# A change to a kernel

A Trainium2 kernel in raw Bass. Each change is traced through the code before it is run; then its result is given, and at the end why.

## The inputs

From the reference program:

~~~python
D_MODEL = 1024
BATCH = 1
SEQ = 512
DEPTH = 2
CHUNK = 64
N_A_LAYERS = DEPTH // 2
N_B_LAYERS = DEPTH - N_A_LAYERS
RWKV_HEAD = 64
RWKV_HEADS = D_MODEL // RWKV_HEAD
DECAY_LORA = 64
A_LORA = 64
GATE_LORA = 160
LNX_EPS = 64e-5
DA_HEAD_DIM = 64
DA_HEADS = D_MODEL // (2 * DA_HEAD_DIM)
DA_V_DIM = 2 * DA_HEAD_DIM
ROPE_DIM = DA_HEAD_DIM // 4
ROPE_THETA = 500000.0
Q_BLOCK = 128
SUBLN_EPS = 1e-5
D_FF = ((8 * D_MODEL + 3 * 256 - 1) // (3 * 256)) * 256
NORM_EPS = 1e-6
MIX_WIDTH = D_MODEL
BRANCH = MIX_WIDTH // 2
GLA_HEADS = 4
GLA_DK = BRANCH // 2 // GLA_HEADS
GLA_DV = BRANCH // GLA_HEADS
GLA_RANK = 16
GLA_TAU = 16.0
GLA_CHUNK = 64
SGU_GROUPS = 4
SGU_CHUNK = 128
SGU_CH = BRANCH // SGU_GROUPS
RET_HEADS = 4
RET_DK = BRANCH // 2 // RET_HEADS
RET_DV = BRANCH // RET_HEADS
RET_CHUNK = 128
ROPE_BASE = 10000.0
POOL_WINDOWS = (2, 4, 8, 16)
POOL_CH = BRANCH // len(POOL_WINDOWS)
DN_ALPHA = (2 * DEPTH) ** 0.25
DN_BETA = (8 * DEPTH) ** -0.25
LN_EPS = 1e-5
def setup_inputs(seed=0):
    out = dict(first_inputs(seed))
    for name, value in second_inputs(seed + 1).items():
        if name != "x":
            out[name + "_2"] = value
    return out
def setup_inputs(seed=0):
    import zlib
    import numpy as np
    out = dict(_drawn_inputs(seed))
    spreads = {}
    factors = {'rw_w1': 3.249,
     'rw_w2': 3.244,
     'rw_lnx_w': 3.751,
     'kv_g': 3.315,
     'k_norm_g': 5.156,
     'da_q_norm_g': 4.976,
     'da_lam_q2': 3.169,
     'da_subln_g': 5.336,
     'l0_b_a_2': 8.0,
     'l0_gla_norm_g_2': 3.67,
     'l0_sgu_ln_g_2': 8.0,
     'l0_sgu_ln_b_2': 31.238,
     'l0_b_s_2': 3.28,
     'l1_ret_norm_g_2': 3.806,
     'l1_pool_scale_2': 8.0,
     'l1_ln_b_2': 2.806}
    for name, (base, spread) in spreads.items():
        noise = np.random.default_rng([zlib.crc32(name.encode()), seed]).standard_normal(out[name].shape)
        drawn = base * np.exp(spread * noise) if base else spread * noise
        out[name] = __import__('jax').numpy.asarray(drawn.astype(out[name].dtype))
    for name, factor in factors.items():
        out[name] = (out[name] * factor).astype(out[name].dtype)
    return out
~~~

## The kernel

This version passes the check below. Parts that the changes do not touch are left out, as marked.

~~~python
from contextlib import ExitStack
import numpy as np
import concourse.bass as bass
from concourse import mybir
F32 = mybir.dt.float32
F32R = mybir.dt.float32r
BF16 = mybir.dt.bfloat16
I32 = mybir.dt.int32
ALU = mybir.AluOpType
ACT = mybir.ActivationFunctionType
AX = mybir.AxisListType
P = 128
S = 512
D = 1024
KT = D // P
TT = S // P
# ... lines 17 to 19 left out
CH = 64
# ... lines 21 to 29 left out
CORE_MASKS = ("incl", "strict", "four_t", "four_n", "eye", "lv2", "lv3", "lv4", "lv5")
# ... lines 31 to 37 left out
def host_constants():
# ... lines 39 to 86 left out
    lv = np.stack(masks, 1).astype(np.float32)
    keep = np.ones((P, S), np.float32)
    keep[:, ::CH] = 0.0
    inv = 500000.0 ** (-np.arange(0, 16, 2, dtype=np.float32) / np.float32(16))
# ... lines 91 to 180 left out
def slot_end(n):
    s = PL.last_step_of_slot[n]
    name, at, cnt, ks = PL.steps[s]
# ... lines 184 to 190 left out
        self.order = []
        self.info = {}
        self.n = {"A": 0, "D": 0}
        self.before = {}
        self.user = {}
    def add(self, key, banks, eng):
        banks = (banks,) if isinstance(banks, int) else tuple(banks)
        self.n[eng] += 1
        self.info[key] = (banks, eng, len(self.order), self.n[eng])
        self.before[key] = [self.user[b] for b in banks if b in self.user]
        for b in banks:
            self.user[b] = ("job", key)
        self.order.append(key)
# ... lines 204 to 225 left out
for _t in range(TT):
# ... lines 227 to 230 left out
    for _at, _what in ((10, ("ks", _t + 1)), (11, ("ru", _t)), (13, ("ro", _t))):
        if _what != ("ks", TT):
# ... lines 233 to 237 left out
UNITS = ((0, 0), (1, 1), (0, 1), (1, 0))
NLV = 5
def tt_half(lv, q, r):
# ... lines 241 to 286 stand in the diff
    for k in range(KT):
        j.add(("xt", k), 4 + k % 2, "A")
# ... lines 289 to 291 left out
        j.step(n)
    j.add(("ksq",), 4, "A")
# ... lines 294 to 331 stand in the diff
    j.add(("gvar",), 5, "A")
    for k in range(KT):
# ... lines 334 to 386 left out
        for what, i in EVEN_AT.get(n, ()):
# ... lines 388 to 409 left out
        for what, i in ODD_AT.get(n, ()):
# ... lines 411 to 447 left out
def build(nc, t, out):
    JB = make_jobs()
    ctx = ExitStack()
    with ctx:
# ... lines 452 to 454 left out
        def size(shape, dt):
            n = 2 if dt == BF16 else 4
            for s in shape[1:]:
                n *= s
            return (n + 31) // 32 * 32
# ... lines 460 to 466 left out
        def sem(name):
            return ctx.enter_context(nc.semaphore(name))
# ... lines 469 to 485 left out
        def here(offset):
            spot = [offset]
            def alloc(name, shape, dt=F32):
                r = at(name, shape, dt, spot[0])
                spot[0] += size(shape, dt)
                return r
            alloc.spot = spot
            return alloc
        a_ = here(arena)
# ... lines 495 to 497 left out
        lamr = a_("lamr", [1, 256])
        lamp = a_("lamp", [1, 128])
# ... lines 500 to 505 stand in the diff
        sgf = a_("sgf", [P, 2, S])
        keep = a_("keep", [P, S])
        pchunk = a_("pchunk", [P, KT, NCH])
        mid_hi = a_("mid_hi", [P, S], F32R)
        mid_lo = a_("mid_lo", [P, S], F32R)
# ... lines 511 to 517 stand in the diff
        b_ = here(x_at + size([P, KT, S], F32))
        btok = b_("btok", [P, D])
        ktok = b_("ktok", [P, D])
# ... lines 521 to 528 stand in the diff
        AV = b_("AV", [P, 2, KT, CH])
        b_ = here(raw_at)
        tmp = b_("tmp", [P, 8, S])
        b_ = here(raw_at)
        At = b_("At", [P, 2, KT, CH])
        Lm = [b_(f"Lm{i}", [P, 2, KT, CH]) for i in range(2)]
        Ak = b_("Ak", [P, 2, KT, CH])
        b_ = here(arena + size([P, KT, S + 1], F32))
        sg_hi = b_("sg_hi", [P, 2, S], F32R)
# ... lines 538 to 542 left out
        b_ = here(arena + size([P, KT, S + 1], F32) + 2 * size([P, KT, S], F32))
        pt8 = b_("pt8", [P, 8, S])
        a_ = here(arena)
# ... lines 546 to 548 left out
        a_ = here(arena)
# ... lines 550 to 560 left out
        a_ = here(arena)
# ... lines 562 to 580 left out
        b_ = here((end - 5 * size([P, S], F32)) // 32 * 32)
# ... lines 582 to 586 left out
        a_ = here(arena)
# ... lines 588 to 592 left out
        PAD = max(POOL_WINDOWS)
# ... lines 594 to 604 left out
        a_ = here(arena)
        ost = a_("ost", [P, TT, D])
        psum = ctx.enter_context(nc.psum_tensor("psum", [P, 8, S], F32))
# ... lines 608 to 618 left out
        job_done = sem("job_done")
        job_a, job_d = sem("job_a"), sem("job_d")
# ... lines 621 to 631 left out
        kn_f, kn_h, kn_l = sem("kn_f"), sem("kn_h"), sem("kn_l")
        at_ready = sem("at_ready")
# ... lines 634 to 639 stand in the diff
        ff_gate, ff_hi, ff_lo = sem("ff_gate"), sem("ff_hi"), sem("ff_lo")
        out_sem = sem("out_sem")
# ... lines 642 to 661 left out
        def bank(i, n=S):
            return psum[:, i, 0:n]
        def job_banks(key):
            return JB.info[key][0]
        def wait_done(eng, key):
            eng.wait_ge(job_done, JB.info[key][2] + 1)
        def wait_job(eng, key):
            _, who, _, n = JB.info[key]
            eng.wait_ge(job_a if who == "A" else job_d, n)
# ... lines 671 to 675 left out
        def wait_banks(eng, key):
            for kind, what in JB.before[key]:
                if kind == "job":
                    wait_job(eng, what)
                else:
                    wait_step(eng, what)
# ... lines 682 to 685 left out
        def c_(name, n=P, o=0):
            return cst[:, CST[name] + o:CST[name] + o + n]
# ... lines 688 to 693 left out
        def halves(h):
            return slice(64 * h, 64 * h + 64)
        def blocks(ap):
# ... lines 697 to 705 stand in the diff
            return at - NORM_AT.index(at) + k + 1
        block = ctx.enter_context(nc.Block())
        @block.sync
        def _(sp):
            def weight_src(n):
# ... lines 711 to 721 left out
                if name in square:
                    src = square[name][:, 256 * i:256 * i + 256].rearrange("(k p) c -> p k c", p=P)
                    return [(w3[:, 0:4, :], src[:, 0:4, :]), (w3[:, 4:8, :], src[:, 4:8, :])]
                if name in inner:
                    w, c0 = inner[name]
                    src = t[w][:, c0 + 256 * i:c0 + 256 * i + 256].rearrange("(k p) c -> p k c", p=P)
# ... lines 728 to 740 left out
            def fill(n):
                if n >= 2:
                    sp.wait_ge(lo_ready, n - 1)
                for dst, src in weight_src(n):
                    sp.dma_start(dst, src).then_inc(raw_full[n % 2], 16)
# ... lines 746 to 748 left out
            def fill_ffn(layer):
                n0 = PL.first_slot[f"gu{layer}"]
                src = t["ffn_w_gu"][layer].rearrange("(k p) (g c) -> p k g c", p=P, g=2)
                with sp.Fori(0, FT // 2) as i:
                    for j in range(2):
                        sp.wait_ge(lo_ready, n0 + j - 1 + 2 * i)
                        d3 = wv(weight_raw[(n0 + j) % 2])
                        for g in range(2):
                            sp.dma_start(d3[:, :, P * g:P * g + P],
                                         src[:, :, g, bass.ds(256 * i + 128 * j, 128)]).then_inc(
# ... lines 759 to 761 left out
                with sp.Fori(0, 2) as i:
                    for j in range(6):
                        sp.wait_ge(lo_ready, n0 + j - 1 + 6 * i)
                        ks = 8 if j % 3 < 2 else 6
# ... lines 766 to 777 left out
            for i, rows in enumerate((ROWS_A, ROWS_B)):
                r = 0
                for name, n in rows:
                    src = t[name]
                    if name in ("k_norm_g", "da_q_norm_g"):
                        src = src if len(src.shape) == 1 else src[0]
# ... lines 784 to 825 left out
            sp.dma_start(posi[:, :], t["positions_2"].to_broadcast([P, S])).then_inc(pos_in, 16)
# ... lines 827 to 838 left out
        def _(pool):
# ... lines 840 to 844 left out
            def low(n, dyn=0):
# ... lines 846 to 868 left out
            for k in range(KT):
# ... lines 870 to 873 left out
                pool.tensor_tensor(rf[:, k, :], rf[:, k, :], tmp[:, 4 + k % 2, :], ALU.mult).then_inc(prep_p, 1)
# ... lines 875 to 877 left out
                ins = pool.memset(state[i][:, :, :], 0.0)
# ... lines 879 to 895 stand in the diff
            low_product("o")
# ... lines 897 to 914 left out
            for g in range(4):
                if g >= 1:
                    pool.wait_ge(win_d, g)
                src = opp[:, g, :]
                for i in range(g + 1):
# ... lines 920 to 925 left out
                    src = dst
# ... lines 927 to 931 left out
        def _(act):
# ... lines 933 to 937 left out
            def ffn(layer):
                s0, n0 = PL.first[f"gu{layer}"], PL.first_slot[f"gu{layer}"]
                with act.Fori(0, FT // 2) as i:
                    for j in range(2):
# ... lines 942 to 945 left out
                        act.activation(hb_hi[:, bass.ds(2 * i + j, 1), :], xf[:, j:j + 1, :],
                                       ACT.Copy).then_inc(ff_hi, 1)
# ... lines 948 to 951 left out
            def high(n, raw_dyn=0, k_dyn=0):
# ... lines 953 to 962 left out
            def empty(key, out_, func=ACT.Copy, **kw):
                wait_done(act, key)
                act.activation(out_, bank(job_banks(key)[0]), func, **kw).then_inc(job_a, 1)
# ... lines 966 to 1046 left out
            act.activation(pv[:, :], psum[:, 7, 0:P + NROWS_B], ACT.Copy).then_inc(job_a, 1)
            high(0)
            act.wait_ge(heads_in, 16)
            act.activation(heads_r[:, :], heads_f[:, :], ACT.Copy).then_inc(heads_ready, 1)
# ... lines 1051 to 1065 left out
            act.activation(midf[64:128, :], psum[64:128, step_banks(s)[0], :], ACT.Copy).then_inc(step_a, 1)
            wait_step(act, s)
            act.activation(mid_hi[64:128, :], midf[64:128, :], ACT.Copy).then_inc(mid_h, 1)
# ... lines 1069 to 1072 left out
            act.activation(mid_hi[0:64, :], midf[0:64, :], ACT.Copy).then_inc(mid_h, 1)
# ... lines 1074 to 1083 left out
            for k in range(KT):
                if k >= 2:
                    act.wait_ge(prep_pe, 2 * (k - 2) + 1)
                act.activation(tmp[:, k % 2, :], kf[:, k, :], ACT.Square, scale=pcol("rw_k_k", k)).then_inc(prep_a, 1)
                act.activation(u0[:, k, :], kf[:, k, :], ACT.Copy, scale=pcol("rw_k_k", k)).then_inc(prep_a, 1)
# ... lines 1089 to 1100 left out
            act.activation(rn, psum[0:16, 4, :], ACT.Sqrt).then_inc(job_a, 1)
            act.wait_ge(kn_f, 1)
            act.activation(mid_hi[0:16, :], rn, ACT.Copy).then_inc(kn_h, 1)
            wait_done(act, ("bonus",))
            act.activation(rt[0:16, :], psum[0:16, 5, :], ACT.Copy).then_inc(job_a, 1)
# ... lines 1106 to 1148 stand in the diff
                                       bank(job_banks(key)[0]).rearrange("p (k c) -> p k c", k=KT),
                                       ACT.Copy).then_inc(job_a, 1)
            act.activation(sg_hi[:, 0, :], sgf[:, 0, :], ACT.Copy)
            act.activation(sg_hi[96:128, 1, :], sgf[96:128, 1, :], ACT.Copy)
            act.activation(bon_hi[:, :], rt[0:16, :], ACT.Copy).then_inc(sg_h, 1)
            high(PL.first_slot["g2"])
            high(PL.first_slot["g2"] + 1)
# ... lines 1156 to 1161 left out
            act.activation(rn, psum[0:16, 5, :], ACT.Sqrt, bias=cst[0:16, C_EPSL:C_EPSL + 1],
                           scale=1.0 / HN).then_inc(job_a, 1)
            act.wait_ge(kn_f, 2)
            act.activation(gn_hi[:, :], rn, ACT.Copy).then_inc(kn_h, 1)
# ... lines 1166 to 1182 left out
            act.activation(col[:, 0:2], psum[:, 7, 0:2], ACT.Exp).then_inc(job_a, 1)
# ... lines 1184 to 1188 left out
            def att_part(w, n):
                for what, k in ATT_AT.get(n, ()):
# ... lines 1191 to 1198 left out
                    elif what == "root":
                        key = ("hsq", w)
                        wait_done(act, key)
                        act.activation(rth[:, :], psum[0:16, job_banks(key)[0], :], ACT.Sqrt,
                                       bias=cst[0:16, C_EPS6:C_EPS6 + 1], scale=1.0 / HN).then_inc(job_a, 1)
                    elif what == "inv":
                        act.wait_ge(kn_f, 3 + at // 8)
                        act.activation(n_hi[:, :], rth[:, :], ACT.Copy).then_inc(kn_h, 1)
# ... lines 1207 to 1358 left out
        def _(dve):
# ... lines 1360 to 1486 left out
            for k in range(KT):
# ... lines 1488 to 1498 left out
                dve.scalar_tensor_tensor(out=tmp[:, 2 + k % 2, :], in0=rf[:, k, :], scalar=pcol("rw_r_k", k),
                                         in1=kf[:, k, :], op0=ALU.mult, op1=ALU.mult).then_inc(prep_d, 1)
                dve.wait_ge(prep_a, 5 * k + 4)
                dve.wait_ge(prep_d, 6 * k + 4)
                dve.tensor_tensor(kf[:, k, :], kf[:, k, :], tmp[:, 6 + k % 2, :], ALU.mult).then_inc(prep_d, 1)
                dve.tensor_tensor(af[:, k, :], af[:, k, :], tmp[:, 6 + k % 2, :], ALU.mult).then_inc(prep_d, 1)
# ... lines 1505 to 1511 left out
            for k in range(KT):
                wait_done(dve, ("kinv", k))
                dve.tensor_tensor(u0[:, k, :], u0[:, k, :], bank(job_banks(("kinv", k))[0]),
                                  ALU.mult).then_inc(job_d, 1)
                wait_job(dve, ("kinv", k))
                link(dve.tensor_tensor(af[:, k, :], af[:, k, :], u0[:, k, :], ALU.mult))
                ins = dve.scalar_tensor_tensor(out=u0[:, k, :], in0=u0[:, k, :], scalar=-1.0, in1=h_sb[:, k, 0:S],
                                               op0=ALU.mult, op1=ALU.mult)
                ins.then_inc(at_ready, 1)
# ... lines 1521 to 1569 stand in the diff
                        wait_job(dve, key)
                        dve.tensor_tensor(new[:, :, :], new[:, :, :], pchunk[:, :, n:n + 1].to_broadcast([P, KT, CH]),
# ... lines 1572 to 1576 left out
            for k in range(KT):
                key = ("gmean", k)
                wait_done(dve, key)
                dve.tensor_tensor(h_sb[:, k, 1:S + 1], h_sb[:, k, 1:S + 1], bank(job_banks(key)[0]),
                                  ALU.subtract).then_inc(job_d, 1)
# ... lines 1582 to 1586 left out
            for k in range(KT):
                key = ("grstd", k)
                wait_done(dve, key)
                dve.tensor_tensor(h_sb[:, k, 1:S + 1], h_sb[:, k, 1:S + 1], bank(job_banks(key)[0]),
                                  ALU.mult).then_inc(job_d, 1)
# ... lines 1592 to 1594 left out
                dve.tensor_tensor(pt8[:, 4 + k % 2, :], pt8[:, 4 + k % 2, :], bank(job_banks(key)[0]),
                                  ALU.mult).then_inc(job_d, 1)
# ... lines 1597 to 1630 left out
            dve.tensor_copy(col[:, 24:28], bank(job_banks(("rtT",))[0], TT)).then_inc(job_d, 1)
# ... lines 1632 to 1801 left out
            def odd_part(n):
                for what, i in ODD_AT.get(n, ()):
# ... lines 1804 to 1845 left out
                    elif what == "win":
                        w = POOL_WINDOWS[i]
                        dve.wait_ge(win_p, i + 1)
                        src = psh[:, i % 2, PAD:PAD + S]
# ... lines 1850 to 1884 left out
        def _(pe):
            order = [0]
            def begin(key):
                assert JB.order[order[0]] == key, (JB.order[order[0]], key)
                order[0] += 1
                wait_banks(pe, key)
                return job_banks(key)[0]
# ... lines 1892 to 1899 left out
            def features(s, v=None, xh=None, xl=None, m_count=2, cols=None, dyn=0, check=True,
                         tile_ready=None, parts=None):
                name, at, n_slots, ks = PL.steps[s]
# ... lines 1903 to 1934 left out
            def tokens(s, v=None, parts=None):
                name, at, n_slots, ks = PL.steps[s]
# ... lines 1937 to 2008 left out
            order[0] += 2
# ... lines 2010 to 2013 left out
                two(bank(b), heads_r[:, P * k:P * k + P], (mid_hi[0:16, :], mid_lo[0:16, :])).then_inc(job_done, 1)
# ... lines 2015 to 2022 stand in the diff
                return ins
            def tok(tt, r):
                return slice(P * tt + CH * r, P * tt + CH * r + CH)
            def pairs(key, tt, left, right, half):
                b = begin((key, tt))
                product64(lambda q, r, k: psum[halves(half(q, r)), b + q, CH * k:CH * k + CH],
                          lambda q, r, k: left[halves(q), k, tok(tt, r)],
# ... lines 2030 to 2080 stand in the diff
                        product64(lambda q, r, k: psum[halves(q), b + r, CH * k:CH * k + CH],
# ... lines 2082 to 2094 stand in the diff
                            pe.wait_ge(s_new, n)
                        b = begin(("X", n))
                        wait_banks(pe, ("Y", n))
                        y = job_banks(("Y", n))[0]
                        def read(q, k):
                            pe.matmul(psum[halves(q), y, CH * k:CH * k + CH], old[halves(q), k, :], rf[halves(q), k, ck],
                                      start=k == 0, stop=False, skip_group_check=True)
                        def give(q, k):
                            return pe.matmul(psum[halves(q), b, CH * k:CH * k + CH], u0[halves(q), k, ck],
                                             old[halves(q), k, :], start=True, stop=True, skip_group_check=True)
# ... lines 2105 to 2109 left out
                            ins = give(0, k)
                        ins.then_inc(job_done, 1)
# ... lines 2112 to 2154 stand in the diff
                pe.wait_ge(gn_q, k + 1)
                pe.matmul(psum[0:16, 5, :], c_("sel64", 16, 16 * k), pt8[:, k % 2, :], start=k == 0,
                          stop=k == KT - 1).then_inc(gn_pe if k < KT - 1 else job_done, 1)
            wait_job(pe, ("Y", NCH - 1))
            for k in range(KT):
                b = begin(("gmean", k))
                pe.matmul(bank(b), c_("blkmean"), h_sb[:, k, 1:S + 1], start=True, stop=True).then_inc(job_done, 1)
# ... lines 2162 to 2204 left out
            def att_part(w, src, n):
                for what, k in ATT_AT.get(n, ()):
# ... lines 2207 to 2220 left out
                    elif what == "rot":
                        wait_job(pe, ("hinv", w, k))
                        b = begin(("rot", w, k))
                        pe.matmul(bank(b), c_("rot1"), src[:, k, :], start=True, stop=True).then_inc(job_done, 1)
# ... lines 2225 to 2474 left out
~~~

## The check

Each version is built for the chip and then run in the instruction-level simulator with its race detector on. The run must end, and the outputs must be finite and agree with the reference within bounds. A version can fail by a data race, a semaphore race, a deadlock, NaN or inf, wrong values, a read of memory that it has not written, or a refusal by the build. The simulator fills memory that was never written with NaN and refuses most reads of bytes that still belong to an earlier tile.

## Change 1, to the kernel above

~~~diff
--- before.py
+++ after.py
@@ -241,46 +241,25 @@
     return q ^ r if lv % 2 else q
 def tt_slot(lv, q, r):
     return q if lv == 1 else tt_half(lv - 1, q, r)
-def tt_buffer(tt, lv):
-    a, b = ((0, 1), (2, 0), (1, 2))[tt % 3]
-    return a if lv % 2 else b
 def core_slots(tt):
     t, c = tt < TT, 2 * (tt - 1)
+    mine = {
+        "start": [("AtX", tt), ("An", tt), ("At", tt)],
+        "Ak": [("Ak", tt)], "AV": [("AV", tt)], "Rb": [("Rb", tt)], "Rk": [("Rk", tt)], "kt": [("kt", tt)],
+    }
+    for lv in range(1, NLV + 1):
+        for kind in "GT":
+            mine[f"{kind}{lv}"] = [(kind, tt, lv, 0), (kind, tt, lv, 1)]
+    chain = {f"{kind}{i}": [(kind, c + i)] for kind in ("X", "U", "SY", "YS") for i in range(2)}
     out = []
-    if t:
-        out += [("M", tt)]
-    if tt:
-        out += [("X", c)]
-    if t:
-        out += [("G", tt, 1), ("Ak", tt)]
-    if tt:
-        out += [("U", c)]
-    if t:
-        out += [("T", tt, 1)]
-    if tt:
-        out += [("S", c)]
-    if t:
-        out += [("G", tt, 2)]
-    if tt:
-        out += [("Y", c)]
-    if t:
-        out += [("T", tt, 2)]
-    if tt:
-        out += [("X", c + 1)]
-    if t:
-        out += [("G", tt, 3)]
-    if tt:
-        out += [("U", c + 1)]
-    if t:
-        out += [("T", tt, 3)]
-    if tt:
-        out += [("S", c + 1)]
-    if t:
-        out += [("G", tt, 4)]
-    if tt:
-        out += [("Y", c + 1)]
-    if t:
-        out += [("T", tt, 4), ("G", tt, 5), ("BK", tt), ("T", tt, 5), ("R", tt), ("AV", tt)]
+    for name in ("start", "X0", "G1", "U0", "T1", "SY0", "G2", "YS0", "T2", "bt", "G3", "X1", "T3", "U1", "G4", "SY1",
+                 "T4", "YS1", "Ak", "G5", "Rb", "T5", "AV", "Rk", "kt"):
+        if name == "bt":
+            out += [("bt", tt)]
+        elif name in chain and tt:
+            out += chain[name]
+        elif name in mine and t:
+            out += mine[name]
     return out
 def make_jobs():
     j = Jobs()
@@ -294,38 +273,31 @@
     j.add(("bonus",), 5, "A")
     for k in range(KT):
         j.add(("kinv", k), 6 + k % 2, "D")
-    low, high = (0, 1), (2, 3)
+    low, high, third, fourth = (0, 1), (2, 3), (4, 5), (6, 7)
     for tt in range(TT + 1):
         for what, n, *lv in core_slots(tt):
-            if what == "M":
-                j.add(("An", n), low, "D")
-                j.add(("At", n), high, "D")
+            if what == "AtX":
                 j.add(("AtX", n), low, "D")
+            elif what == "An":
+                j.add(("An", n), high, "D")
+            elif what == "At":
+                j.add(("At", n), fourth, "D")
             elif what == "G":
-                j.add(("G", n, lv[0]), low if lv[0] in (3, 5) else high, "D")
+                j.add(("G", n, *lv), high if lv[1] else low, "D")
+            elif what == "T":
+                j.add(("T", n, *lv), high if lv[1] else low, "A")
             elif what == "Ak":
-                j.add(("Ak", n), low, "D")
-            elif what == "T":
-                if lv[0] < NLV:
-                    tn = low if lv[0] in (2, 4) else high
-                    j.add(("Tn", n, lv[0], 0), tn[0], "A")
-                    j.add(("Tn", n, lv[0], 1), tn[1], "D")
-                j.add(("Tt", n, lv[0]), low if lv[0] in (1, 3) else high, "A")
-            elif what == "R":
-                j.add(("Rb", n), low, "D")
-                j.add(("Rk", n), high, "D")
-            elif what == "AV":
-                j.add(("AV", n), low, "A")
-            elif what == "BK":
-                j.add(("bt", n), (4, 5), "A")
-                j.add(("kt", n), (6, 7), "A")
+                j.add(("Ak", n), fourth, "D")
+            elif what in ("Rb", "Rk"):
+                j.add((what, n), third, "D")
+            elif what in ("AV", "kt", "bt"):
+                j.add((what, n), fourth, "A")
             elif what == "X":
                 j.add(("X", n), 4, "D")
             elif what == "U":
-                j.add(("U", n), (6, 7), "A")
-            elif what == "S":
+                j.add(("U", n), fourth, "A")
+            elif what == "YS":
                 j.add(("S", n), 4, "D")
-            elif what == "Y":
                 j.add(("Y", n), 5, "A")
     for k in range(KT):
         j.add(("gmean", k), 6 + k % 2, "D")
@@ -500,6 +472,7 @@
         a_ = here(arena)
         h_sb = a_("h_sb", [P, KT, S + 1])
         kf = a_("kf", [P, KT, S])
+        raf = here(a_.spot[0])("raf", [P, 2 * KT, S])
         rf = a_("rf", [P, KT, S])
         af = a_("af", [P, KT, S])
         vt = a_("vt", [P, TT, D])
@@ -511,7 +484,8 @@
         midf_at = a_.spot[0]
         midf = a_("midf", [P, S])
         lvl = here(midf_at)("lvl", [P, len(CORE_MASKS), CH])
-        xs = here(midf_at - 2 * size([P, S], F32))("xs", [P, KT, CH])
+        xs = here(midf_at + size([P, len(CORE_MASKS), CH], F32))("xs", [P, KT, CH])
+        Ti = here(midf_at - 2 * size([P, S], F32))("Ti", [P, 2, 2, 4, CH])
         b_ = here(x_at)
         u0 = b_("u0", [P, KT, S])
         u1 = b_("u1", [P, KT, S])
@@ -521,8 +495,7 @@
         state = [b_(f"state{i}", [P, KT, CH]) for i in range(2)]
         us = b_("us", [P, 2, KT, CH])
         b_ = here(w_at)
-        Tt = [b_(f"Tt{i}", [P, 2, KT, CH]) for i in range(3)]
-        Tn = b_("Tn", [P, 2, KT, CH])
+        TT2 = [b_(f"TT{i}", [P, 2, 2, 2, 4, CH]) for i in range(2)]
         Gs = b_("Gs", [P, 2, KT, CH])
         Rb = b_("Rb", [P, 2, KT, CH])
         Rk = b_("Rk", [P, 2, KT, CH])
@@ -634,6 +607,7 @@
         zero_ready = sem("zero_ready")
         level_ready = sem("level_ready")
         f_ready, at_copied = sem("f_ready"), sem("at_copied")
+        sy_done = sem("sy_done")
         s_new = sem("s_new")
         sg_h, sg_l = sem("sg_h"), sem("sg_l")
         gn_q, gn_pe, gn_aff = sem("gn_q"), sem("gn_pe"), sem("gn_aff")
@@ -697,9 +671,13 @@
             return ap.rearrange("p b (k c) -> p (b k) c", c=CH)
         def whole(tile):
             return tile[:, :, :, :].rearrange("p b k c -> p (b k) c")
-        def mask(name):
+        def mask(name, n=2 * KT):
             at_ = CORE_MASKS.index(name)
-            return lvl[:, at_:at_ + 1, :].to_broadcast([P, 2 * KT, CH])
+            return lvl[:, at_:at_ + 1, :].to_broadcast([P, n, CH])
+        def inverse(lv, g, kind):
+            return TT2[lv % 2][:, g, :, kind, :, :]
+        def split_k(ap, g):
+            return ap.rearrange("p b (k c) -> p b k c", c=CH)[:, :, 4 * g:4 * g + 4, :]
         def square_buffer(i):
             return (xf[:, :, :], pt8[:, 6:8, :], sgate[:, :, :], tq2[:, :, :])[i]
         def hn_pe_count(at, k):
@@ -879,17 +857,17 @@
             ins.then_inc(zero_ready, 1)
             pool.wait_ge(lvl_in, 16)
             for tt in range(TT):
-                f = tt_buffer(tt, 1)
                 wait_job(pool, ("AtX", tt))
-                pool.tensor_tensor(whole(Tt[f]), whole(Tt[f]), mask("eye"), ALU.add).then_inc(f_ready, 1)
+                for g in range(2):
+                    for slot in range(2):
+                        part = TT2[1][:, g, slot, 1, :, :]
+                        pool.tensor_tensor(part, part, mask("eye", 4), ALU.add).then_inc(f_ready, 1)
                 pool.wait_ge(at_copied, tt + 1)
                 for lv in range(2, NLV + 1):
-                    if lv > 3:
-                        wait_done(pool, ("G", tt, lv - 2))
-                    elif lv == 3:
-                        wait_done(pool, ("G", tt, 1))
+                    if lv >= 3:
+                        wait_done(pool, ("G", tt, lv - 2, 1))
                     elif tt:
-                        wait_done(pool, ("G", tt - 1, 4))
+                        wait_done(pool, ("G", tt - 1, 4, 1))
                     pool.tensor_tensor(whole(Lm[(lv + 1) % 2]), whole(At), mask(f"lv{lv}"),
                                        ALU.mult).then_inc(level_ready, 1)
             low_product("g2")
@@ -1106,43 +1084,42 @@
             act.wait_ge(lvl_in, 16)
             for tt in range(TT + 1):
                 for what, n, *lv in core_slots(tt):
-                    if what == "M":
+                    if what == "At":
                         wait_job(act, ("At", n))
                         if n:
                             act.wait_ge(level_ready, (NLV - 1) * n)
-                        act.activation(whole(At), blocks(psum[:, 2:4, :]), ACT.Copy).then_inc(at_copied, 1)
+                        act.activation(whole(At), blocks(psum[:, 6:8, :]), ACT.Copy).then_inc(at_copied, 1)
                     elif what == "T":
-                        to = Tt[tt_buffer(n, lv[0] + 1)]
+                        key = ("T", n, *lv)
+                        wait_done(act, key)
+                        b = job_banks(key)[0]
                         if lv[0] < NLV:
-                            key = ("Tn", n, lv[0], 0)
-                            wait_done(act, key)
-                            act.activation(Tn[:, 0, :, :], bank(job_banks(key)[0]).rearrange("p (k c) -> p k c", c=CH),
-                                           ACT.Copy).then_inc(job_a, 1)
-                        key = ("Tt", n, lv[0])
+                            act.activation(TT2[(lv[0] + 1) % 2][:, lv[1], :, :, :, :].rearrange("p b t k c -> p (b t k) c"),
+                                           blocks(psum[:, b:b + 2, :]), ACT.Copy).then_inc(job_a, 1)
+                        else:
+                            act.activation(Ti[:, lv[1], :, :, :].rearrange("p b k c -> p b (k c)"),
+                                           psum[:, b:b + 2, 0:4 * CH], ACT.Copy).then_inc(job_a, 1)
+                    elif what in ("bt", "kt"):
+                        key = (what, n)
                         wait_done(act, key)
-                        b = job_banks(key)
-                        act.activation(whole(to), blocks(psum[:, b[0]:b[0] + 2, :]), ACT.Copy).then_inc(job_a, 1)
-                    elif what == "BK":
-                        for name, to in (("bt", btok), ("kt", ktok)):
-                            key = (name, n)
-                            wait_done(act, key)
-                            b = job_banks(key)
-                            act.activation(to[:, :].rearrange("p (b c) -> p b c", b=2), psum[:, b[0]:b[0] + 2, :],
-                                           ACT.Copy).then_inc(job_a, 1)
+                        b = job_banks(key)[0]
+                        to, m = btok if what == "bt" else ktok, P if n < TT else CH
+                        act.activation(to[0:m, :].rearrange("p (b c) -> p b c", b=2), psum[0:m, b:b + 2, :],
+                                       ACT.Copy).then_inc(job_a, 1)
                     elif what == "AV":
                         key = ("AV", n)
                         wait_done(act, key)
                         if n:
                             wait_job(act, ("X", 2 * n - 1))
-                        b = job_banks(key)
-                        act.activation(whole(AV), blocks(psum[:, b[0]:b[0] + 2, :]), ACT.Copy).then_inc(job_a, 1)
+                        b = job_banks(key)[0]
+                        act.activation(whole(AV), blocks(psum[:, b:b + 2, :]), ACT.Copy).then_inc(job_a, 1)
                     elif what == "U":
                         key = ("U", n)
                         wait_done(act, key)
-                        h = halves(n % 2)
+                        h = halves(1 - n % 2)
                         act.activation(us[h, :, :, :].rearrange("p b k c -> p (b k) c"), blocks(psum[h, 6:8, :]),
                                        ACT.Copy).then_inc(job_a, 1)
-                    elif what == "Y":
+                    elif what == "YS":
                         key = ("Y", n)
                         wait_done(act, key)
                         act.activation(h_sb[:, :, 1 + CH * n:1 + CH * n + CH],
@@ -1521,49 +1498,49 @@
             dve.wait_ge(lvl_in, 16)
             for tt in range(TT + 1):
                 for what, n, *lv in core_slots(tt):
-                    if what == "M":
-                        wait_done(dve, ("An", n))
-                        dve.tensor_tensor(whole(Tn), blocks(psum[:, 0:2, :]), mask("four_n"), ALU.mult
-                                          ).then_inc(job_d, 1)
-                        wait_done(dve, ("At", n))
-                        dve.tensor_tensor(whole(Lm[0]), blocks(psum[:, 2:4, :]), mask("four_t"), ALU.mult
-                                          ).then_inc(job_d, 1)
-                        wait_done(dve, ("AtX", n))
-                        dve.tensor_tensor(whole(Tt[tt_buffer(n, 1)]), blocks(psum[:, 0:2, :]), mask("four_t"),
-                                          ALU.mult).then_inc(job_d, 1)
-                    elif what == "G":
-                        key = ("G", n, lv[0])
+                    if what in ("AtX", "An"):
+                        key = (what, n)
                         wait_done(dve, key)
                         b = job_banks(key)[0]
-                        dve.tensor_tensor(whole(Gs), blocks(psum[:, b:b + 2, :]), mask("eye"), ALU.add
+                        kind = 1 if what == "AtX" else 0
+                        for g in range(2):
+                            ins = dve.tensor_tensor(TT2[1][:, g, :, kind, :, :], split_k(psum[:, b:b + 2, :], g),
+                                                    lvl[:, None, CORE_MASKS.index("four_t" if kind else "four_n"),
+                                                        None, :].to_broadcast([P, 2, 4, CH]), ALU.mult)
+                        ins.then_inc(job_d, 1)
+                    elif what == "At":
+                        key = ("At", n)
+                        wait_done(dve, key)
+                        dve.tensor_tensor(whole(Lm[0]), blocks(psum[:, 6:8, :]), mask("four_t"), ALU.mult
                                           ).then_inc(job_d, 1)
+                    elif what == "G":
+                        key = ("G", n, *lv)
+                        wait_done(dve, key)
+                        b = job_banks(key)[0]
+                        dve.tensor_tensor(Gs[:, :, 4 * lv[1]:4 * lv[1] + 4, :], split_k(psum[:, b:b + 2, :], 0),
+                                          lvl[:, None, CORE_MASKS.index("eye"), None, :].to_broadcast([P, 2, 4, CH]),
+                                          ALU.add).then_inc(job_d, 1)
                     elif what == "Ak":
                         key = ("Ak", n)
                         wait_done(dve, key)
                         b = job_banks(key)[0]
                         dve.tensor_tensor(whole(Ak), blocks(psum[:, b:b + 2, :]), mask("strict"), ALU.mult
                                           ).then_inc(job_d, 1)
-                    elif what == "T" and lv[0] < NLV:
-                        key = ("Tn", n, lv[0], 1)
+                    elif what in ("Rb", "Rk"):
+                        key = (what, n)
                         wait_done(dve, key)
-                        dve.tensor_copy(Tn[:, 1, :, :], bank(job_banks(key)[0]).rearrange("p (k c) -> p k c", c=CH)
-                                        ).then_inc(job_d, 1)
-                    elif what == "R":
-                        for name, to in (("Rb", Rb), ("Rk", Rk)):
-                            key = (name, n)
-                            wait_done(dve, key)
-                            b = job_banks(key)[0]
-                            dve.tensor_tensor(whole(to), blocks(psum[:, b:b + 2, :]), mask("incl"), ALU.mult
-                                              ).then_inc(job_d, 1)
+                        b = job_banks(key)[0]
+                        dve.tensor_tensor(whole(Rb if what == "Rb" else Rk), blocks(psum[:, b:b + 2, :]), mask("incl"),
+                                          ALU.mult).then_inc(job_d, 1)
                     elif what == "X":
                         key = ("X", n)
                         wait_done(dve, key)
                         wait_job(dve, ("AV", n // 2))
                         dve.tensor_tensor(xs[:, :, :], bank(job_banks(key)[0]).rearrange("p (k c) -> p k c", c=CH),
                                           AV[:, n % 2, :, :], ALU.add).then_inc(job_d, 1)
-                    elif what == "S":
+                    elif what == "YS":
                         key = ("S", n)
-                        wait_done(dve, key)
+                        wait_done(dve, ("Y", n))
                         old, new = state[n % 2], state[(n + 1) % 2]
                         dve.tensor_tensor(new[:, :, :], bank(job_banks(key)[0]).rearrange("p (k c) -> p k c", c=CH),
                                           old[:, :, :], ALU.add).then_inc(job_d, 1)
@@ -2015,8 +1992,8 @@
             pe.wait_ge(at_ready, KT)
             pe.wait_ge(prep_p, 2 * KT)
             pe.wait_ge(zero_ready, 1)
-            def product64(out, left, right, units=UNITS, **kw):
-                for k in range(KT):
+            def product64(out, left, right, units=UNITS, ks=range(KT)):
+                for k in ks:
                     for q, r in units:
                         ins = pe.matmul(out(q, r, k), left(q, r, k), right(q, r, k), start=True, stop=True,
                                         skip_group_check=True)
@@ -2030,51 +2007,49 @@
                           lambda q, r, k: right[halves(q), k, tok(tt, r)]).then_inc(job_done, 1)
             for tt in range(TT + 1):
                 for what, n, *lv in core_slots(tt):
-                    if what == "M":
-                        if n:
-                            wait_done(pe, ("G", n - 1, 5))
+                    if what == "AtX":
+                        pairs("AtX", n, af, u0, lambda q, r: q ^ r)
+                    elif what == "An":
                         pairs("An", n, u0, af, lambda q, r: r)
+                    elif what == "At":
                         pairs("At", n, af, u0, lambda q, r: r)
-                        pairs("AtX", n, af, u0, lambda q, r: q ^ r)
                     elif what == "Ak":
                         pairs("Ak", n, kf, u0, lambda q, r: r)
-                    elif what == "R":
-                        pairs("Rb", n, af, rf, lambda q, r: r)
+                    elif what == "Rb":
+                        pairs("Rb", n, af, rf, lambda q, r: 1 - r)
+                    elif what == "Rk":
                         pairs("Rk", n, kf, rf, lambda q, r: r)
                     elif what == "G":
-                        lv = lv[0]
+                        lv, g = lv
                         if lv == 1:
+                            wait_job(pe, ("An", n))
                             wait_job(pe, ("At", n))
-                            pe.wait_ge(at_copied, n + 1)
                         else:
                             pe.wait_ge(level_ready, (NLV - 1) * n + lv - 1)
-                            wait_job(pe, ("Tn", n, lv - 1, 0))
-                            wait_job(pe, ("Tn", n, lv - 1, 1))
-                        b = begin(("G", n, lv))
-                        left = Lm[(lv + 1) % 2]
+                            wait_job(pe, ("T", n, lv - 1, g))
+                        b = begin(("G", n, lv, g))
+                        left, inv = Lm[(lv + 1) % 2], inverse(lv, g, 0)
                         product64(lambda q, r, k: psum[halves(tt_half(lv, q, r)), b + r, CH * k:CH * k + CH],
-                                  lambda q, r, k: left[halves(r), q, k, :],
-                                  lambda q, r, k: Tn[halves(r), tt_slot(lv, q, r), k, :]).then_inc(job_done, 1)
+                                  lambda q, r, k: left[halves(r), q, 4 * g + k, :],
+                                  lambda q, r, k: inv[halves(r), tt_slot(lv, q, r), k, :],
+                                  ks=range(4)).then_inc(job_done, 1)
                     elif what == "T":
-                        lv = lv[0]
-                        wait_job(pe, ("G", n, lv))
+                        lv, g = lv
+                        wait_job(pe, ("G", n, lv, g))
                         if lv == 1:
-                            pe.wait_ge(f_ready, n + 1)
-                        else:
-                            wait_job(pe, ("Tt", n, lv - 1))
-                        inv = Tt[tt_buffer(n, lv)]
+                            pe.wait_ge(f_ready, 4 * n + 2 * g + 2)
+                        b = begin(("T", n, lv, g))
+                        inv = inverse(lv, g, 1)
                         if lv < NLV:
-                            b = begin(("Tn", n, lv, 0))
-                            begin(("Tn", n, lv, 1))
                             product64(lambda q, r, k: psum[halves(r), b + tt_half(lv, q, r), CH * k:CH * k + CH],
                                       lambda q, r, k: inv[halves(tt_half(lv, q, r)), tt_slot(lv, q, r), k, :],
-                                      lambda q, r, k: Gs[halves(tt_half(lv, q, r)), r, k, :]).then_inc(job_done, 2)
-                        b = begin(("Tt", n, lv))
+                                      lambda q, r, k: Gs[halves(tt_half(lv, q, r)), r, 4 * g + k, :], ks=range(4))
+                        at_ = 4 if lv < NLV else 0
                         product64(lambda q, r, k: psum[halves(tt_half(lv + 1, q, r)), b + tt_half(lv, q, r),
-                                                       CH * k:CH * k + CH],
-                                  lambda q, r, k: Gs[halves(tt_half(lv, q, r)), r, k, :],
-                                  lambda q, r, k: inv[halves(tt_half(lv, q, r)), tt_slot(lv, q, r), k, :]
-                                  ).then_inc(job_done, 1)
+                                                       CH * (at_ + k):CH * (at_ + k) + CH],
+                                  lambda q, r, k: Gs[halves(tt_half(lv, q, r)), r, 4 * g + k, :],
+                                  lambda q, r, k: inv[halves(tt_half(lv, q, r)), tt_slot(lv, q, r), k, :],
+                                  ks=range(4)).then_inc(job_done, 1)
                     elif what == "AV":
                         wait_job(pe, ("Ak", n))
                         b = begin(("AV", n))
@@ -2082,13 +2057,22 @@
                                   lambda q, r, k: Ak[halves(r), q, k, :],
                                   lambda q, r, k: vt[halves(r), n, CH * (2 * k + q):CH * (2 * k + q) + CH]
                                   ).then_inc(job_done, 1)
-                    elif what == "BK":
-                        for name, src in (("bt", af), ("kt", kf)):
-                            b = begin((name, n))
-                            for j in range(KT):
-                                ins = pe.transpose(psum[:, b + j // 4, P * (j % 4):P * (j % 4) + P],
-                                                   src[:, j, P * n:P * n + P], c_("ident"))
-                            ins.then_inc(job_done, 1)
+                    elif what == "kt":
+                        b = begin(("kt", n))
+                        for j in range(KT):
+                            ins = pe.transpose(psum[:, b + j // 4, P * (j % 4):P * (j % 4) + P],
+                                               kf[:, j, P * n:P * n + P], c_("ident"))
+                        ins.then_inc(job_done, 1)
+                    elif what == "bt":
+                        if n < TT:
+                            pe.wait_ge(at_copied, n + 1)
+                        b = begin(("bt", n))
+                        m = P if n < TT else CH
+                        for j in range(KT):
+                            at_ = KT * S + S * j + P * n - CH
+                            ins = pe.transpose(psum[0:m, b + j // 4, P * (j % 4):P * (j % 4) + P],
+                                               raf[:, :, :].rearrange("p k s -> p (k s)")[:, at_:at_ + m], c_("ident"))
+                        ins.then_inc(job_done, 1)
                     elif what == "X":
                         old, ck = state[n % 2], slice(CH * n, CH * n + CH)
                         if n:
@@ -2112,43 +2096,45 @@
                     elif what == "U":
                         wait_job(pe, ("X", n))
                         if n % 2 == 0:
-                            wait_job(pe, ("Tt", n // 2, NLV))
+                            wait_job(pe, ("T", n // 2, NLV, 0))
+                            wait_job(pe, ("T", n // 2, NLV, 1))
+                            if n // 2 + 1 < TT:
+                                pe.wait_ge(at_copied, n // 2 + 2)
                         b = begin(("U", n))
                         r = n % 2
-                        inv = Tt[tt_buffer(n // 2, NLV + 1)]
-                        product64(lambda q, r, k: psum[halves(r), b + q, CH * k:CH * k + CH],
-                                  lambda q, r, k: inv[halves(q), tt_slot(NLV + 1, q, r), k, :],
+                        product64(lambda q, r, k: psum[halves(1 - r), b + q, CH * k:CH * k + CH],
+                                  lambda q, r, k: Ti[halves(q), k // 4, tt_slot(NLV + 1, q, r), k % 4, :],
                                   lambda q, r, k: xs[halves(q), k, :], units=((0, r), (1, r))).then_inc(job_done, 1)
-                    elif what == "S":
-                        h = halves(n % 2)
-                        b = begin(("S", n))
-                        for left, right in ((ktok, None), (btok, us)):
-                            if right is not None:
-                                wait_job(pe, ("U", n))
-                            else:
-                                wait_job(pe, ("kt", n // 2))
-                            for k in range(KT):
-                                for q in range(2):
-                                    c = slice(CH * (2 * k + q), CH * (2 * k + q) + CH)
-                                    ins = pe.matmul(psum[halves(q), b, CH * k:CH * k + CH], left[h, c],
-                                                    vt[h, n // 2, c] if right is None else right[h, q, k, :],
-                                                    start=right is None and k == 0, stop=right is not None,
-                                                    skip_group_check=True)
-                        ins.then_inc(job_done, 1)
-                    elif what == "Y":
-                        h = halves(n % 2)
-                        order[0] += 1
-                        y = job_banks(("Y", n))[0]
-                        wait_job(pe, ("Rk", n // 2))
-                        for right in (Rk, Rb):
-                            for k in range(KT):
-                                for q in range(2):
-                                    c = slice(CH * (2 * k + q), CH * (2 * k + q) + CH)
-                                    ins = pe.matmul(psum[halves(q), y, CH * k:CH * k + CH],
-                                                    vt[h, n // 2, c] if right is Rk else us[h, q, k, :],
-                                                    right[h, q, k, :], start=False, stop=right is Rb,
-                                                    skip_group_check=True)
-                        ins.then_inc(job_done, 1)
+                    elif what in ("SY", "YS"):
+                        hv, hu = halves(n % 2), halves(1 - n % 2)
+                        if what == "SY":
+                            wait_job(pe, ("bt", (n + 1) // 2))
+                            wait_job(pe, ("kt", n // 2))
+                            wait_job(pe, ("Rk", n // 2))
+                            wait_job(pe, ("U", n))
+                            wait_banks(pe, ("S", n))
+                        else:
+                            pe.wait_ge(sy_done, n + 1)
+                            order[0] += 2
+                        st, y = job_banks(("S", n))[0], job_banks(("Y", n))[0]
+                        for k in range(KT):
+                            for q in range(2):
+                                c, ck = slice(CH * (2 * k + q), CH * (2 * k + q) + CH), slice(CH * k, CH * k + CH)
+                                v, u = vt[hv, n // 2, c], us[hu, q, k, :]
+                                if what == "SY":
+                                    pe.matmul(psum[halves(q), y, ck], v, Rk[hv, q, k, :],
+                                              start=False, stop=False, skip_group_check=True)
+                                    ins = pe.matmul(psum[halves(q), st, ck], btok[hu, c], u,
+                                                    start=k == 0, stop=False, skip_group_check=True)
+                                else:
+                                    pe.matmul(psum[halves(q), st, ck], ktok[hv, c], v,
+                                              start=False, stop=True, skip_group_check=True)
+                                    ins = pe.matmul(psum[halves(q), y, ck], u, Rb[hu, q, k, :],
+                                                    start=False, stop=True, skip_group_check=True)
+                        if what == "SY":
+                            ins.then_inc(sy_done, 1)
+                        else:
+                            ins.then_inc(job_done, 2)
             def gvar(k):
                 if k == 0:
                     wait_banks(pe, ("gvar",))
~~~

### Trace

1. The hunks, in order.
- `core_slots` becomes a name list: start (AtX, An, At), X0, G1, U0, T1, SY0, G2, YS0, T2, bt, G3, X1, T3, U1, G4, SY1, T4, YS1, Ak, G5, Rb, T5, AV, Rk, kt. `bt` runs for tt=0..4.
- `make_jobs` uses bank pairs (0,1), (2,3), (4,5), (6,7). G and T are split by k half g.
- Memory: new `raf` over rf and af, `xs` moved past `lvl`, `Ti` over mid_hi/mid_lo, `TT2` in place of Tt and Tn.
- `sy_done` and the helpers `mask(n)`, `inverse`, `split_k` are added.
- Pool adds the eye in four parts and waits on new G keys.
- ACT handles At, T, bt/kt, AV, U (other half) and Y.
- DVE handles AtX/An, At, half G, Rb/Rk, and S after Y.
- PE reworks G, T, bt/kt, U and SY/YS.

2. Does PE's order match `j.order`? At tt=1 jobs run AtX, An, At, X0, G1.0, G1.1, U0, T1.0, T1.1, G2.0, G2.1, S0, Y0. SY adds no job. PE calls begin for each of the others, and at YS does `order[0] += 2` with `then_inc(job_done, 2)`. The positions agree, and every later begin asserts them.
Engine job counts: DVE does AtX, An, At, X, G1, G2, S..., Ak, G5, Rb, Rk; ACT does U, T1, Y, T2, bt, T3, U, T4, Y, T5, AV, kt. Both match the "D" and "A" order of `add`.

3. Does each buffer hold what its reader expects? T1 writes Tn to `psum[halves(r), b + (q^r)]`, blocks 0-3, and Tt at blocks 4-7 on halves(q). The copy goes to TT2[0] as (b t k), 2*2*4 = 16 blocks against 2*8. G2 reads `inv[halves(r), tt_slot(2)]`, slot q^r. T2 reads kind 1 at half q, slot q^r. These agree. T5 writes halves(q), bank b+(q^r), columns 0-255, into Ti; U reads `Ti[halves(q), k // 4, q^r, k % 4]`. All four half/bank pairs are filled. Closed.

4. TT2 lifetimes. TT2[1] is written by DVE at start, by Pool's eye, and by ACT after T2 and T4. `f_ready` is 4 per tile; T1 g=0 waits for 4n+2, g=1 for 4n+4, matching Pool's g-major order. The next tile's AtX write waits for a PE job after T5, the last reader. TT2[0] from T1(n+1) follows T4(n) on PE in the same way. Size: 2*8192 = 16384 bytes, equal to 3*4096+4096. Closed.

5. Lm and At. Lm[0] takes At's product and lv3, lv5; Lm[1] takes lv2, lv4. Pool waits for G1.1 before lv3, G2.1 before lv4, G3.1 before lv5, and G4.1 of the previous tile before lv2. DVE's next Lm[0] write follows G5 through `wait_done(dve, key)`. ACT's next At copy waits for `(NLV - 1) * n`. Closed.

6. At has two readers of banks 6,7 but only DVE counts as the job. Can U0 or bt overwrite before ACT copies? U0 at tt has n=2(tt-1) and waits `at_copied` >= tt+1. At tt=0, bt waits for 1. At tt=4 there is no At and U6 skips the wait. ACT waits for DVE's At job first, so their reads do not collide either.

7. The shifted btok. For j, `at_ = KT*S + S*j + P*n - CH`: rows 0-63 hold chunk 2n-1, rows 64-127 chunk 2n. For n=0 rows 0-63 come from rf's last 64 columns or the preceding af row; they are written, finite, and never used. For n=4, m=64 and j=7 ends at 8192, the exact end of raf. SY for chunk 2 uses half 1 of bt(1); chunk 3 uses half 0 of bt(2); chunk 7 uses bt(4). The wait `("bt", (n + 1) // 2)` names those. bt(tt) is issued after SY0, so ACT's overwrite cannot pass SY0's reads; SY1 follows it. `us` and `Rb` sit on half 1-n%2, ktok, vt and Rk on n%2, so contraction rows agree.

8. Accumulation in banks 4 and 5. X starts Y at k=0 in bank 5; SY adds Rk and YS adds Rb. S starts at k=0 in bank 4 with btok and adds ktok in YS. The Trainium skill's PSUM page says a start clears only its bank and written quadrants; q=0 and q=1 are disjoint quadrants, and G2 between them uses banks 0-3. No second start hits either bank. Rb and Rk take (4,5) only after YS1, waiting for S and Y.

9. Do different row tiles meet in a bank? The same page says such writes must be kept apart. In SY bank 5 is always fed from hv and bank 4 from hu; YS reverses that. `pe.wait_ge(sy_done, n + 1)` waits for SY's last matmul, and matmuls complete in order. X's reads into bank 5 finish before SY, which waits on U, itself behind job X. G pairs row r with bank b+r, T row tt_half with bank b+tt_half, U row q with bank b+q. Closed.

10. Do waits form a cycle? At tt=1, SY0 needs U0 copied; ACT reaches it after the At copy. U0 needs `at_copied` 2, which needs level_ready 4, and Pool reaches 4 after G3 of tile 0. G2 needs T1 on ACT, before Y in ACT's order. DVE waits for Y only after G2. YS needs Rb: the Rk wait on job_d covers the earlier Rb. bt needs U0's copy and U1 needs bt's copy, both earlier on ACT. No cycle.

11. Remaining reads and writes. Gs halves are rewritten after T(lv-1,g) on PE. Ti is overwritten after U1 of the old tile, and the next U0 waits for T5.0 and T5.1. S waits for Y done, which includes S by count. DVE operands have at most three free dims and one PSUM input. DVE's two AtX writes put the increment on the second; the skill calls that queue strict FIFO.

12. Does the new placement hit live data? Ti takes 4096 bytes, exactly mid_hi plus mid_lo, whose last use before the core is kinv. `rt`, read after the core, is written by ACT after bonus while mid_lo is still wanted for kinv, so it should not be in Ti. xs runs from midf_at+2304 to +4352, 2048 bytes past old lvl. midf is the last item of this arena layout, but the arena's end and what follows are in lines left out. This is the one place not closed.

13. Forecast: the version should pass. The riskiest access is the cross-tile accumulation into banks 4 and 5 from swapped row halves, closed by `pe.wait_ge(sy_done, n + 1)`. The residual doubt is the unseen space under xs, then acceptance of the `None` indexing on `lvl`.

Verdict before the run: it passes the check (chance of passing: 85 in 100).

### Result

The version passed the check. It also gave the right result on a Trainium2 chip.

## Why change 1 passed

A near version failed with a data race:

~~~text
PsumBankConflict: PSUM bank conflict (core 0): PE WRITE(psum) and the earlier Activation READ(psum) both use PSUM bank 6, partitions 64-95, and nothing orders them: the earlier instruction is Activation instruction #194 and engine PE is only synchronized with Activation instructions through #193.
Prior Instruction I-1468 : ACT Activation wait:S[level_ready]>=4 out=[dt.float32@At_100_set:[[1024, 128], [1, 1024]]] in=[dt.float32@psum_set+3072:[[4096, 128], [1, 1024]], 0, 1, 0] func=ActivationFunctionType.Copy  update:S[at_copied]++1
[cut]
~~~

From that version to this one:

~~~diff
--- before.py
+++ after.py
@@ -2065,4 +2065,6 @@
                         ins.then_inc(job_done, 1)
                     elif what == "bt":
+                        if n < TT:
+                            pe.wait_ge(at_copied, n + 1)
                         b = begin(("bt", n))
                         m = P if n < TT else CH
@@ -2097,4 +2099,6 @@
                             wait_job(pe, ("T", n // 2, NLV, 0))
                             wait_job(pe, ("T", n // 2, NLV, 1))
+                            if n // 2 + 1 < TT:
+                                pe.wait_ge(at_copied, n // 2 + 2)
                         b = begin(("U", n))
                         r = n % 2
~~~

The place that could most easily have broken is the hand-over of banks 6 and 7. `j.add(("At", n), fourth, "D")` records DVE as the only reader, yet ACT also copies `psum[:, 6:8, :]` into `At`. `wait_banks` therefore orders the next PE writer behind DVE only. From the code, an unregistered reader needs a wait of its own unless another wait already covers it.

In tile 1 the first later PE writer is `("U", 0)`. Its `pe.wait_ge(at_copied, n // 2 + 2)` asks for 2, the value ACT's tile 1 copy produces. In tile 0 no U runs, and `bt` waits for 1. For U(6) there is no further At, so `n // 2 + 1 < TT` skips the wait.

The near version lacked both waits. Its message names ACT #194, waiting for `level_ready` >= 4 and incrementing `at_copied`: that is the copy for tile 1. The PE instruction is not named. It is likely U(0), which writes `psum[halves(1 - r), b + q, ...]`, partitions 64-127 from bank 6, and comes before `bt` in that tile. ACT cannot start the copy until Pool has finished lv5 of tile 0, so it can be late.

The PSUM page states that two engines on one bank and quadrant collide. The near version also ran `bt` of tile 0 without its wait, and the message does not name that tile's copy. There G2, earlier on PE, already waits for ACT's T1 jobs, which follow the `At` copy in ACT's order.

The trace in hindsight. Step 6 decided it: it saw that At's banks have two readers while "only DVE counts as the job", and counted the waits as tt+1 for U0 and 1 for `bt` at tile 0, both right on a recount. Step 13 ranked the accumulation in banks 4 and 5 as riskier; the near run failed in bank 6. Step 12 rested on left-out lines for the space under `xs` (midf_at+2304 to +4352) and on inference for where `rt` lies. The pass settles that the build takes the layout and the `None` indexing on `lvl`, and that the checker finds no fault there. The chip run gave the right result too.

To carry over. When a job moves to other PSUM banks or the job order changes, list every engine that reads those banks, including reads the job table does not record. For each, find the first later writer on every tile, first and last included, and the wait that orders it.
